# A change to a kernel

A Trainium2 kernel in Tile. Each change is traced through the code before it is run; then its result is given, and at the end why.

## The inputs

From the reference program:

~~~python
D_MODEL = 1024
BATCH = 1
SEQ = 512
DEPTH = 1
D_MIX = D_MODEL
D_ATTN = D_MIX // 2
D_LRU = D_MIX - D_ATTN
HEAD_DIM = 64
N_ATTN_HEADS = D_ATTN // HEAD_DIM
N_LRU_BLOCKS = 8
LRU_BLOCK = D_LRU // N_LRU_BLOCKS
CONV_WIDTH = 4
LRU_C = 8.0
Q_BLOCK = 128
N_GROUPS = 4
EXPERTS_PER_GROUP = 4
N_EXPERTS = N_GROUPS * EXPERTS_PER_GROUP
TOP_K_IN_GROUP = 2
D_EXPERT = D_MODEL // 2
LN_EPS = 1e-5
RMS_EPS = 1e-6
NEG_INF = -1e30
DEEPNORM_ALPHA = (2.0 * DEPTH) ** 0.25
DEEPNORM_BETA = (8.0 * DEPTH) ** -0.25
D_IN = 3 * D_ATTN + N_ATTN_HEADS + 2 * D_LRU
kernel_name = "fox_rglru_hmoe_adaln_deepnorm_block"
_first_inputs = setup_inputs
_narrow_inputs = setup_inputs
~~~

## The kernel

This version passes the check below. Parts that the changes do not touch are left out, as marked.

~~~python
from contextlib import ExitStack
import concourse.bass as bass
import concourse.tile as tile
from concourse import mybir
from concourse._compat import with_exitstack
from concourse.masks import make_identity
F32 = mybir.dt.float32
F32R = mybir.dt.float32r
BF = mybir.dt.bfloat16
I32 = mybir.dt.int32
AF = mybir.ActivationFunctionType
OP = mybir.AluOpType
AX = mybir.AxisListType
PSUM = bass.MemoryType.PSUM
DRAM = bass.MemoryType.DRAM
ET = mybir.EngineType
S = 512
D = 1024
NT = 4
NH = 8
NE = 16
DE = 512
NST = 2
CAPS = [128] * NST + [192, 160, 128, 112, 96, 96, 80, 80] + [64] * 6
XCAP = 64
SEQ = [0, 1, 10, 2, 4, 11, 3, 5, 12, 6, 7, 13, 8, 9, 14, 15]
NSLOT = 32
LOV = (1672,)
NPRE_ = 3
PG = (1,)
ALPHA = 2.0 ** 0.25
BIG = 8192
MAN = {ET.SP, ET.PE}
def TAIL(d):
    S, N, T, PV, oh, oe, L, SS, RT, RE, RL, UM, UMv, UA, UAv, SX = (d[k] for k in ("S_", "N_", "T_", "PV_", "oh", "oe", "L", "SS", "RT", "RE", "RL", "UM", "UMv", "UA", "UAv", "SX"))
    open_e3, ada11, ada2, ahead, pre_split, st = (d[k] for k in ("open_e3", "ada11", "ada2", "ahead", "pre_split", "st"))
    return [
        S[9], oh(3, 0), T[8], N[9], PV[7], oe(3, 0),
        S[10], oh(3, 1), T[9], N[10], PV[8], oe(3, 1), SS[2],
        oh(2, 0), L[3][0], T[10], PV[9], oe(2, 0), ada11,
        oh(2, 1), L[3][1], PV[10], SS[1], oe(2, 1), open_e3,
        oh(1, 0), L[3][2], L[2][0], SS[0], oe(1, 0), L[3][3], L[2][1], oh(1, 1), RT[3], oe(1, 1),
        RE[3], L[2][2], L[1][0], oh(0, 0), UM[3], RL[3], L[2][3], oe(0, 0), L[1][1], oh(0, 1), RT[2], RE[2],
        oe(0, 1), L[0][0], L[1][2], UA[3], L[0][1], RL[2], SX[3], UMv[2], L[0][2], L[1][3], UA[2], RT[1], RE[1],
        L[0][3], RT[0], RE[0], RL[1], UMv[1], UA[1], UM[0], SX[2], SX[1], ahead(3), ada2(11), UA[0],
        pre_split(0), pre_split(1), RL[0], SX[0],
    ]
@with_exitstack
def block_kernel(ctx, tc, x, c, w_ada, b_ada, w_in, b_f, conv_w, conv_b, w_rg, b_rg, w_ig, b_ig,
                 lru_lambda, g_attn, g_lru, w_out, ln1_g, ln1_b, w_grp, b_grp, w_exp, b_exp,
                 w_e_gate, w_e_up, w_e_down, ln2_g, ln2_b, out, dbg=None):
    nc = tc.nc
    V, A, G, T, SP = nc.vector, nc.scalar, nc.gpsimd, nc.tensor, nc.sync
    dbg = dbg or {}
    cnt = [0]
    def mark(n):
        if "_marks" in dbg:
            dbg["_marks"].append((nc.next_id(), n))
    def nm(p):
        cnt[0] += 1
        return f"{p}{cnt[0]}"
    cp = ctx.enter_context(tc.tile_pool(name="cp", bufs=1))
    tp = ctx.enter_context(tc.tile_pool(name="tp", bufs=10))
    sp_ = ctx.enter_context(tc.tile_pool(name="sp", bufs=4))
    pp = ctx.enter_context(tc.tile_pool(name="pp", bufs=8, space=PSUM))
    dp = ctx.enter_context(tc.tile_pool(name="dp", bufs=1, space=DRAM))
    ctx.enter_context(tc.manual_schedule(engines=MAN))
    def const(shape, dt, name):
        return cp.tile(shape, dt, name=name)
    def t2k(shape, dt=F32, name="t2k"):
        return tp.tile(shape, dt, tag="t2k", name=nm(name))
    def sm(shape, dt=F32, name="sm"):
        return sp_.tile(shape, dt, tag=name, name=nm(name))
    def ps(shape=(128, 512), dt=F32):
        return pp.tile(list(shape), dt, tag="ps", name=nm("ps"))
    def split(hi, lo, src):
        A.copy(hi, src)
        V.tensor_sub(lo, src, hi.bitcast(F32))
    def mm3(o, l, r, start, stop):
        T.matmul(o, l[0], r[0], start=start, stop=False)
        T.matmul(o, l[0], r[1], start=False, stop=False)
        T.matmul(o, l[1], r[0], start=False, stop=stop)
    def bcast_row(dram_row, n):
        return bass.AP(tensor=dram_row.tensor, offset=dram_row.offset, ap=[[0, 128], [1, n]])
    mark('constants')
    ident = const([128, 128], F32, "ident")
    make_identity(nc, ident)
    utri = t2k([128, 128], name="utri")
    G.memset(utri, 1.0)
    G.affine_select(utri, utri, pattern=[[1, 128]], compare_op=OP.is_gt, fill=0.0, base=0, channel_multiplier=-1)
    utrib = const([128, 128], BF, "utrib")
    V.tensor_copy(utrib, utri)
    onesb = const([128, 128], BF, "onesb")
    G.memset(onesb, 1.0)
    ones1 = const([128, 1], F32, "ones1")
    G.memset(ones1, 1.0)
    nhalf = const([128, 4], F32, "nhalf")
    G.memset(nhalf, -0.5)
    selp = const([128, 8], F32, "selp")
    V.tensor_add(selp, ident[:, 0:8], ident[:, 32:40])
    V.tensor_add(selp, selp, ident[:, 64:72])
    V.tensor_add(selp, selp, ident[:, 96:104])
    s4 = const([128, 1], F32, "s4")
    V.tensor_reduce(s4, ident[:, 0:97:32], axis=AX.X, op=OP.add)
    s5 = const([128, 128], F32, "s5")
    V.tensor_add(s5, s4.to_broadcast([128, 128]), ident[:, 1:2].to_broadcast([128, 128]))
    iota1 = t2k([128, 128], name="iota1")
    G.iota(iota1, pattern=[[1, 128]], base=1, channel_multiplier=0, allow_small_or_imprecise_dtypes=True)
    iota1b = const([128, 128], BF, "iota1b")
    V.tensor_copy(iota1b, iota1)
    cidx = const([128, NT, 2], BF, "cidx")
    G.iota(cidx[:, :, 0], pattern=[[0, NT]], base=0, channel_multiplier=1, allow_small_or_imprecise_dtypes=True)
    G.iota(cidx[:, :, 1], pattern=[[128, NT]], base=-BIG, channel_multiplier=0, allow_small_or_imprecise_dtypes=True)
    desc4 = const([128, 4], F32, "desc4")
    G.iota(desc4, pattern=[[-1, 4]], base=4, channel_multiplier=0, allow_small_or_imprecise_dtypes=True)
    desc16 = const([128, 16], F32, "desc16")
    G.iota(desc16, pattern=[[-1, 16]], base=16, channel_multiplier=0, allow_small_or_imprecise_dtypes=True)
    eio = const([128, 16], F32, "eio")
    G.iota(eio, pattern=[[1, 16]], base=0, channel_multiplier=0, allow_small_or_imprecise_dtypes=True)
    half = const([128, 1], F32, "half")
    V.tensor_single_scalar(half, ident[:, 0:1], 0.0, op=OP.mult)
    V.tensor_scalar(half[64:128], half[64:128], 1.0, None, op0=OP.add)
    keyb = const([128, 16], F32, "keyb")
    V.tensor_scalar(keyb, eio, -1.0, None, op0=OP.mult)
    for e in range(NST):
        V.tensor_scalar(keyb[:, e:e + 1], keyb[:, e:e + 1], 1e6 * (NST - e), None, op0=OP.add)
    NC_ = (S - min(CAPS)) // XCAP
    thr = const([128, 16, NC_], F32, "thr")
    p_ = 0
    while p_ < 16:
        n_ = 1
        while p_ + n_ < 16 and CAPS[p_ + n_] == CAPS[p_]:
            n_ += 1
        G.iota(thr[:, p_:p_ + n_, :], pattern=[[0, n_], [XCAP, NC_]], base=CAPS[p_], channel_multiplier=0,
               allow_small_or_imprecise_dtypes=True)
        p_ += n_
    mark('small parameters')
    c8 = t2k([8, 128], name="c8")
    SP.dma_start(c8, c.rearrange("o (k p) -> (o k) p", p=128))
    v64 = t2k([80, 128], name="v64")
    G.memset(v64[0:8], 0.0)
    A.dma_start(v64[8:24], b_ada[0, 0:2048].rearrange("(k p) -> k p", p=128))
    A.dma_start(v64[64:80], b_ada[0, 3072:5120].rearrange("(k p) -> k p", p=128))
    for r0, src in ((40, conv_b), (44, b_rg), (48, b_ig), (52, lru_lambda), (56, g_attn), (60, g_lru)):
        A.dma_start(v64[r0:r0 + 4], src.rearrange("o (k p) -> (o k) p", p=128))
# ... lines 146 to 151 left out
    ph = tc.alloc_tile_pool(name="ph", bufs=1, side="left")
    def m4(shape, dt, name="m4"):
        return ph.tile(shape, dt, tag="m4", bufs=6, name=nm(name))
    mh = [m4([128, 2, S], F32R, "mh") for _ in range(2)]
    ml = [m4([128, 2, S], F32R, "ml") for _ in range(2)]
    psel = tc.alloc_tile_pool(name="psel", bufs=1, side="left")
    identr = psel.tile([128, 128], F32R, name="identr")
# ... lines 159 to 162 left out
    mnegr = psel.tile([128, 128], F32R, name="mnegr")
    V.tensor_copy(mnegr, mneg)
    p0 = tc.alloc_tile_pool(name="p0", bufs=1, side="left")
    xt0 = [p0.tile([128, D], F32, name=f"x0{t}") for t in range(NT)]
    for t in range(NT):
        SP.dma_start(xt0[t], x[0, t * 128:(t + 1) * 128, :])
    rw = tc.alloc_tile_pool(name="rw", bufs=1, side="right")
    r1 = tc.alloc_tile_pool(name="r1", bufs=1, side="right")
    uh = r1.tile([128, 8, S], F32R, name="uh")
    ul = r1.tile([128, 8, S], F32R, name="ul")
    pz = tc.alloc_tile_pool(name="pz", bufs=1, side="right")
    NRW, NHL = 5, 4
    RAW = (rw, "raw", NRW)
    ring = [RAW] * NRW
    def raw(shape, name="raw", src=None):
        if src is None:
            src = ring[0]
            ring.append(ring.pop(0))
        pool, tag, n = src
        return pool.tile(shape, F32, tag=tag, bufs=n, name=nm(name))
    def hilo(shape):
        return (rw.tile(shape, F32R, tag="whi", bufs=NHL, name=nm("whi")),
                rw.tile(shape, F32R, tag="wlo", bufs=NHL, name=nm("wlo")))
# ... lines 186 to 198 left out
    hi_.__exit__(None, None, None)
    def ada_load(j, src=None):
        ws = []
        for kh in range(4):
            w = raw([128, 2, 512], "wa", src)
            SP.dma_start(w, w_ada[0, kh * 256:(kh + 1) * 256, j * 512:(j + 1) * 512].rearrange("(k p) n -> p k n", p=128))
            ws.append(w)
        return ws
    def ada_part(ws):
        mark("ada_part"+"-".join(str(z) for z in ()))
        p = ps()
        for k in range(8):
            kk = k % 4
            T.matmul(p[32 * kk:32 * kk + 32, :], cb[:, k, :], ws[k // 2][:, k % 2, :], start=k < 4, stop=k >= 4)
        part = t2k([128, 512], F32, "part")
        A.copy(part, p)
        return part
# ... lines 216 to 220 left out
    def ada_T(j, part):
        p = ps()
        for b in range(4):
            T.matmul(p[:, b:b + 1], part[:, b * 128:(b + 1) * 128], s4, start=True, stop=True)
        o, b0, dst, shift = (j % 2) * 4, *{0: (8, shT, True), 1: (16, sc1T, False), 3: (64, shfT, True), 4: (72, scfT, False)}[j // 2]
        if shift:
            V.tensor_add(dst[:, o:o + 4], p[:, 0:4], vt[:, b0 + o:b0 + o + 4])
        else:
            V.scalar_tensor_tensor(dst[:, o:o + 4], p[:, 0:4], 1.0, vt[:, b0 + o:b0 + o + 4], op0=OP.add, op1=OP.add)
    def rsqrt(dst, src, n=1):
        G.tensor_tensor(dst, src, nhalf[:, 0:n], op=OP.pow)
    def ln_stats(src):
        st = sm([128, 2, 6], name="st")
        for h in range(2):
            V.bn_stats(st[:, h, :], src[:, h * 512:(h + 1) * 512])
        mv = sm([128, 2], name="mv")
        V.bn_aggr(mv, st)
        ve = sm([128, 1], name="ve")
        V.tensor_scalar(ve, mv[:, 1:2], 1e-5, None, op0=OP.add)
        rs = sm([128, 1], name="rs")
        rsqrt(rs, ve)
        return mv[:, 0:1], rs
    mark('u = LN(x) * (1 + sc) +')
    xnT = p0.tile([128, 8, S], F32, name="xnT")
    def lnx(t):
        mark("lnx"+"-".join(str(z) for z in (t,)))
        mu, rs = ln_stats(xt0[t])
        V.tensor_scalar(xt0[t], xt0[t], mu, rs, op0=OP.subtract, op1=OP.mult)
        for g in range(2):
            p = ps([128, 4, 128])
            for b in range(4):
                T.transpose(p[:, b, :], xt0[t][:, (g * 4 + b) * 128:(g * 4 + b + 1) * 128], ident)
            (A.copy if g else V.tensor_copy)(xnT[:, g * 4:g * 4 + 4, t * 128:(t + 1) * 128], p)
    def win_load(c0):
        mark("win_load"+"-".join(str(z) for z in ()))
        r = raw([128, 8, 128], "wi")
        SP.dma_start(r, w_in[0, :, c0:c0 + 128].rearrange("(k p) n -> p k n", p=128))
        hl = hilo([128, 8, 128])
        A.copy(hl[0], r)
        (V if c0 in LOV else G if 1536 <= c0 else V).tensor_sub(hl[1], r, hl[0].bitcast(F32))
        return hl
# ... lines 262 to 266 left out
    def w_ahead():
        if len(whl) < len(wseq):
            whl.append(win_load(wseq[len(whl)]))
    pn = [0]
    def next_w():
        hl = whl[pn[0]]
        pn[0] += 1
        return hl
    u = (uh, ul)
    NPRE = NPRE_
    def u_half(g):
        for k in range(g * 4, g * 4 + 4):
            V.tensor_scalar(xnT[:, k, :], xnT[:, k, :], sc1T[:, k:k + 1], shT[:, k:k + 1], op0=OP.mult, op1=OP.add)
            A.copy(uh[:, k, :], xnT[:, k, :])
            (G if k in (5, 7) else V).tensor_sub(ul[:, k, :], xnT[:, k, :], uh[:, k, :].bitcast(F32))
    pre = []
    wf = p0.tile([128, 8, 32], F32, name="wf")
    A.dma_start(wf, w_in[0, :, 1536:1568].rearrange("(k p) n -> p k n", p=128))
    pfq = ps()
    def f_half(g):
        for k in range(4):
            T.matmul(pfq[32 * k:32 * k + 32, :], wf[:, g * 4 + k, :], xnT[:, g * 4 + k, :], start=g == 0, stop=g == 1)
    def proj_half(n, g):
        if g == 0:
            pre.append(ps())
        for k in range(g * 4, g * 4 + 4):
            mm3(pre[n], [w[:, k, :] for w in whl[n]], [w[:, k, :] for w in u], k == 0, k == 7)
    ws2 = ada_load(2, (pz, "pz", 4))
    ws0 = ada_load(0, RAW)
    w_ahead()
    ws3 = ada_load(3, (pz, "pz", 4))
    w_ahead()
    ws1 = ada_load(1, RAW)
    w_ahead()
    bdr = []
    for wsrc in (w_rg, w_ig):
# ... lines 303 to 307 left out
        bdr.append(r)
    part = ada_part(ws2)
    lnx(0)
    pst = ps()
# ... lines 312 to 316 left out
    lnx(3)
    part = ada_part(ws0)
    ada_T(0, part)
    u_half(0)
    f_half(0)
    proj_half(0, 0)
    ada_T(3, ada_part(ws3))
    ada_T(1, ada_part(ws1))
    u_half(1)
    for n in range(1, NPRE):
# ... lines 327 to 364 left out
    def proj():
        mark("proj"+"-".join(str(z) for z in ()))
        n = pn[0]
        hl = next_w()
        w_ahead()
        if n < NPRE:
            proj_half(n, 1)
            return pre[n]
        p = ps()
        for k in range(8):
            mm3(p, [w[:, k, :] for w in hl], [w[:, k, :] for w in u], k == 0, k == 7)
        return p
    rows = {}
    def ada_row1(j, src=None):
        part = ada_part(ada_load(j, src))
        G.dma_start(part[1:2, :], b_ada[0:1, j * 512:(j + 1) * 512])
        return part
    def ada_row2(j, part):
        mark("ada_row2"+"-".join(str(z) for z in (j,)))
        p = ps()
        T.matmul(p, s5, part, start=True, stop=True)
        o = slice((j % 2) * 512, (j % 2) * 512 + 512)
        if j < 6:
            V.tensor_scalar(gtm[:, o], p, 1.0, None, op0=OP.add)
        else:
            A.activation(gtf[:, o], p, AF.Identity, bias=1.0)
    gtm = psel.tile([128, D], F32, name="gtm")
    gtf = const([128, D], F32, "gtf")
    mark('fgate')
    sel = psel.tile([128, NH, 128], F32R, name="sel")
    V.tensor_copy(sel, selp.unsqueeze(2).to_broadcast([128, NH, 128]))
    ncum = psel.tile([128, S], F32R, name="ncum")
# ... lines 397 to 402 left out
    pl = tc.alloc_tile_pool(name="pl", bufs=1, side="left", reuse_waits="tile")
    bd = []
    def split_bd():
        for g, r in enumerate(bdr):
            hl = (pl.tile([128, 4, 128], F32R, name=f"bdh{g}"), pl.tile([128, 4, 128], F32R, name=f"bdl{g}"))
            split(hl[0], hl[1], r)
            bd.append(hl)
    la = pl.tile([128, 4, S], F32, name="la")
    lb = pl.tile([128, 4, S], F32, name="lb")
    lx = pl.tile([128, 4, S], F32, name="lx")
    def lru_conv(i, p):
        mark("lru_conv"+"-".join(str(z) for z in (i,)))
        xb = pl.tile([128, 3 + S], F32, tag="xb", bufs=2, name=nm("xb"))
# ... lines 416 to 432 left out
        A.activation(tr, pr, AF.Tanh, bias=hbr[:, i:i + 1], scale=0.5)
        ti = t2k([128, S], name="ti")
        A.activation(ti, pi, AF.Tanh, bias=hbr[:, 4 + i:5 + i], scale=0.5)
# ... lines 436 to 447 left out
        A.activation(fa, fa, AF.Ln, bias=1.0)
# ... lines 449 to 467 left out
    f_chain()
    parts = {}
    for i in range(2, 4):
        pg.append(proj())
        parts[2 + i] = ada_row1(2 + i)
    for i in range(4):
        A.activation(lb[:, i, :], lb[:, i, :], AF.Sqrt, scale=0.25)
# ... lines 475 to 485 left out
    def lru_ss():
        mark("lru_ss"+"-".join(str(z) for z in ()))
        for i in range(1, 4):
            G.tensor_add(lb[:, 0, :], lb[:, 0, :], lb[:, i, :])
        ssL = ps([128, 4])
        for t in range(NT):
            T.matmul(ssL[:, t:t + 1], lb[:, 0, t * 128:(t + 1) * 128], ones1, start=True, stop=True)
        V.tensor_scalar(rL, ssL, 1.0 / 512, 1e-6, op0=OP.mult, op1=OP.add)
        for t in range(NT):
            rsqrt(rL[:, t:t + 1], rL[:, t:t + 1])
# ... lines 496 to 498 left out
    def v_trans(g, vt_):
        mark("v_trans"+"-".join(str(z) for z in (g,)))
        p = ps([128, NT, 128])
        for t in range(NT):
            T.transpose(p[:, t, :], vt_[:, t * 128:(t + 1) * 128], ident)
        o = slice(g * 128, g * 128 + 128)
        split(vv[0][:, :, o], vv[1][:, :, o], p)
    for g in range(4):
        p = proj()
        if g == 1:
            lru_ss()
            pl.release()
            pa = tc.alloc_tile_pool(name="pa", bufs=1, side="left", reuse_waits="tile")
            vv = [pa.tile([128, NT, 512], F32R, name=f"v{j}") for j in range(2)]
# ... lines 513 to 517 left out
        if g < 2:
            ada_row2(4 + g, parts[4 + g])
        parts[6 + g] = ada_part(ada_load(6 + g))
        if g >= 2:
            ada_T(4 + g, parts[4 + g])
    qk = {}
    def qk_evac(i, n, p):
        mark("qk_evac"+"-".join(str(z) for z in (i,)))
        hl = [pa.tile([128, S], F32R, name=nm("qk")) for j in range(2)]
        if n == 0:
            A.mul(hl[0], p, 0.125)
            V.scalar_tensor_tensor(hl[1], p, 0.125, hl[0].bitcast(F32), op0=OP.mult, op1=OP.subtract)
        else:
            A.copy(hl[0], p)
            V.tensor_sub(hl[1], p, hl[0].bitcast(F32))
        qk[i, n] = hl
    qk_evac(0, 0, proj())
    v_trans(3, vT[3])
    ada_T(8, parts[8])
    qk_evac(0, 1, proj())
    ada_T(9, parts[9])
    scsh = dp.tile([2, D], F32, name="scsh")
    pst = ps()
    T.transpose(pst[0:16, 0:128], sfT, ident)
    sfr = t2k([16, 128], name="sfr")
    A.copy(sfr, pst[0:16, 0:128])
    G.dma_start(scsh.rearrange("a (k p) -> (a k) p", p=128), sfr)
    SP.dma_start(wr[:, :, 0:4], w_grp[0].rearrange("(k p) n -> p k n", p=128))
    SP.dma_start(wr[:, :, 4:20], w_exp[0].rearrange("(k p) n -> p k n", p=128))
    SP.dma_start(brow[:, 0:4], bcast_row(b_grp, 4))
    SP.dma_start(brow[:, 4:20], bcast_row(b_exp, 16))
    def fold_router():
        p = ps([128, 20])
        for k in range(8):
            T.matmul(p, shfT[:, k:k + 1].to_broadcast([128, 128]), wr[:, k, :], start=k == 0, stop=k == 7)
        V.tensor_add(brow, brow, p)
        V.tensor_mul(wr, wr, scfT.unsqueeze(2).to_broadcast([128, 8, 20]))
    st = {}
    def proj_chunks(i, n):
        def go(c):
            def f_():
                mark("proj_chunks"+"-".join(str(z) for z in (i,n,)))
                if c == 0:
                    st["hl"] = next_w()
                    w_ahead()
                    st["p"] = ps()
                hl, p = st["hl"], st["p"]
                for k in (2 * c, 2 * c + 1):
                    mm3(p, [w[:, k, :] for w in hl], [w[:, k, :] for w in u], k == 0, k == 7)
                if c == 3:
                    qk_evac(i, n, p)
            return f_
        return [go(c) for c in range(4)]
    def wo_raw(k):
        mark("wo_raw"+"-".join(str(z) for z in ()))
        r = raw([128, D], "wo", RAW)
        SP.dma_start(r, w_out[0, k * 128:(k + 1) * 128, :])
        (V if k % 2 else G).tensor_mul(r, r, gtm)
        return r
    def wo_fold(r, gcol):
        mark("wo_fold"+"-".join(str(z) for z in ()))
        hl = hilo([128, D])
        g = vt[:, gcol:gcol + 1]
        A.mul(hl[0], r, g)
        V.scalar_tensor_tensor(hl[1], r, g, hl[0].bitcast(F32), op0=OP.mult, op1=OP.subtract)
        return hl
    def load_wo(n, k0):
        def f_():
            st[n] = [wo_raw(k0 + k) for k in range(4)]
        return f_
    def fold_wo(n, gcol, ks):
        def f_():
            for k in ks:
                st[n][k] = wo_fold(st[n][k], gcol + k)
        return f_
    def open_e1():
        r1.release()
        st["e1"] = tc.alloc_tile_pool(name="e1", bufs=1, side="right", reuse_waits="tile")
        st["er"] = (st["e1"], "er", NE1)
        st["xt"] = [raw([128, D], "xt", st["er"]) for t in range(NT)]
        for t in range(NT):
            SP.dma_start(st["xt"][t], x[0, t * 128:(t + 1) * 128, :])
    def x_alpha(t):
        def f_():
            A.mul(X(t), X(t), ALPHA)
        return f_
    def X(t):
        return st["xt"][t]
    def lru_out(t, h):
        def f_():
            mark("lru_out"+"-".join(str(z) for z in (t,h,)))
            p = ps()
            for k in range(4):
                mm3(p, [m[k // 2][:, k % 2, t * 128:(t + 1) * 128] for m in (mh, ml)],
                    [w[:, h * 512:(h + 1) * 512] for w in st["woL"][k]], k == 0, k == 3)
            xs = X(t)[:, h * 512:(h + 1) * 512]
            return lambda: V.scalar_tensor_tensor(xs, p, rL[:, t:t + 1], xs, op0=OP.mult, op1=OP.add)
        return f_
    def ada1(j):
        def f_():
            parts[j] = ada_row1(j, st["er"])
        return f_
    def ada2(j):
        return lambda: ada_row2(j, parts[j])
    def load_rows():
        for n_, src in (("g1", ln1_g), ("b1", ln1_b), ("scf", scsh[1:2, :]), ("shf", scsh[0:1, :])):
            rowt[n_] = raw([128, D], n_, st["er"])
            SP.dma_start(rowt[n_], bcast_row(src, D))
    rowt = {}
    mark('expert weights')
    NE1, NE3, NE2 = 8, 8, 4
    wq = {}
    def e_src(e):
        for w in (w_e_gate, w_e_up):
            for g in range(4):
                if isinstance(e, int):
                    yield [128, 2, DE], w[0, e, g * 256:(g + 1) * 256, :].rearrange("(k p) n -> p k n", p=128)
                else:
                    yield [128, 2, DE], w[0, bass.ds(e, 1), g * 256:(g + 1) * 256, :].rearrange("o (k p) n -> p (o k) n", p=128)
        for g in range(4):
            if isinstance(e, int):
                yield [128, D], w_e_down[0, e, g * 128:(g + 1) * 128, :]
            else:
                yield [128, D], w_e_down[0, bass.ds(e, 1), g * 128:(g + 1) * 128, :].rearrange("o p n -> p (o n)")
    def e_split(r, eng=None):
        hl = hilo(list(r.shape))
        A.copy(hl[0], r)
        (eng or V).tensor_sub(hl[1], r, hl[0].bitcast(F32))
        return hl
    def e_load(e, n0=0, n1=12):
        mark("e_load"+"-".join(str(z) for z in ()))
        ws = []
        for shape, src in list(e_src(e))[n0:n1]:
            r = raw(shape, "er")
            SP.dma_start(r, src)
            ws.append(r)
        return ws
    mark('attention')
    u2d = dp.tile([S, D], F32, name="u2d")
    x2d = dp.tile([S, D], F32, name="x2d")
    lg = const([128, NT, 20], F32, "lg")
    rA = const([128, 4], F32, "rA")
    sqs, ats, prs, pts = {}, {}, {}, {}
    def n_pairs(qi):
        return (4, 2, 1, 1)[qi]
    def att_S(qi, i):
        mark("att_S"+"-".join(str(z) for z in (qi,i,)))
        ke, npr = (qi + 1) * 128, n_pairs(qi)
        qs = slice(qi * 128, ke)
        nmx = sm([128, 2, 4], name="nmx")
        ss = sm([128, 2, 4], name="ss")
        pr = [t2k([128, npr, ke], name="pr") for _ in range(2)]
        lg_ = [ps([128, npr, ke]) for _ in range(2)]
        for n in range(npr):
            for j in range(2):
                b = 64 * j
                o = lg_[j][:, n, :]
                ql = [q[b:b + 64, qs] for q in qk[i + n, 0]]
                kl = [k[b:b + 64, 0:ke] for k in qk[i + n, 1]]
                T.matmul(o, sel[b:b + 64, 2 * (i + n) + j, :], ncum[b:b + 64, 0:ke], start=True, stop=False)
                T.matmul(o, ql[0], kl[0], start=False, stop=False)
                T.matmul(o, ql[0], kl[1], start=False, stop=False)
                T.matmul(o, ql[1], kl[0], start=False, stop=False)
                T.matmul(lg_[j][:, n, qs], identr, mnegr, start=False, stop=True)
        for j in range(2):
            V.tensor_reduce(nmx[:, j, 0:npr], lg_[j], axis=AX.X, op=OP.max, negate=True)
        for n in range(npr):
            for j in range(2):
                A.activation(pr[j][:, n, :], lg_[j][:, n, :], AF.Exp, bias=nmx[:, j, n:n + 1], accum_out=ss[:, j, n:n + 1])
        prs[qi, i] = pr, ss
    def att_N(qi, i):
        mark("att_N"+"-".join(str(z) for z in (qi,i,)))
        pr, ss = prs[qi, i]
        rc = sm([128, 2, 4], name="rcs")
        npr = n_pairs(qi)
        V.reciprocal(rc[:, :, 0:npr], ss[:, :, 0:npr])
        for n in range(npr):
            for j in range(2):
                V.tensor_scalar(pr[j][:, n, :], pr[j][:, n, :], rc[:, j, n:n + 1], None, op0=OP.mult)
    def att_T(qi, i):
        mark("att_T"+"-".join(str(z) for z in (qi,i,)))
        pr = prs.pop((qi, i))[0]
        pts[qi, i] = []
        cols = [[(pr[j][:, q, :], kb) for j in range(2)] for q in range(n_pairs(qi)) for kb in range(qi + 1)]
        for k0 in range(0, len(cols), 2):
            cs = cols[k0:k0 + 2]
            p = ps([128, 2, 2, 128])
            for n, c in enumerate(cs):
                for j, (src, kb) in enumerate(c):
                    T.transpose(p[:, n, j, :], src[:, kb * 128:(kb + 1) * 128], ident)
            hl = [t2k([128, 2, 2, 128], F32R, "pt") for _ in range(2)]
            split(hl[0][:, 0:len(cs)], hl[1][:, 0:len(cs)], p[:, 0:len(cs)])
            pts[qi, i].append(hl)
    def att_PV(qi, i):
        mark("att_PV"+"-".join(str(z) for z in (qi,i,)))
        if i == 0:
            ats[qi] = m4([128, 2, 4, 128], F32R, "at")
            sqs[qi] = t2k([128, 4, 128], name="sq")
        npr = n_pairs(qi)
# ... lines 717 to 735 left out
    def att_ss(qi):
        mark("att_ss"+"-".join(str(z) for z in (qi,)))
        asq = ps([128, 1])
        for k in range(4):
            T.matmul(asq, sqs[qi][:, k, :], ones1, start=k == 0, stop=k == 3)
        V.tensor_scalar(rA[:, qi:qi + 1], asq, 1.0 / 512, 1e-6, op0=OP.mult, op1=OP.add)
        rsqrt(rA[:, qi:qi + 1], rA[:, qi:qi + 1])
# ... lines 743 to 750 left out
        A.activation(jk, src, AF.Square, bias=nmu, accum_out=vs)
# ... lines 752 to 756 left out
    def out_half(qi, h):
        def f_():
            mark("out_half"+"-".join(str(z) for z in (qi,h,)))
            p = ps()
            for k in range(4):
                mm3(p, (ats[qi][:, 0, k, :], ats[qi][:, 1, k, :]), [w[:, h * 512:(h + 1) * 512] for w in st["woA"][k]], k == 0, k == 3)
            xs = X(qi)[:, h * 512:(h + 1) * 512]
            osum[qi, h] = sm([128, 1], name=f"xsum{h}")
            return lambda: V.scalar_tensor_tensor(xs, p, rA[:, qi:qi + 1], xs, op0=OP.mult, op1=OP.add, accum_out=osum[qi, h])
        return f_
    def ln_sum(sums):
        nmu = sm([128, 1], name="nmu1")
        V.tensor_scalar(nmu, sums[0], sums[1], -1.0 / D, op0=OP.add, op1=OP.mult)
        return nmu
    def ln_sq(src, nmu):
        jk = t2k([128, D], BF, "jk")
        vs = sm([128, 1], name="vs1")
        A.activation(jk, src, AF.Square, bias=nmu, accum_out=vs)
        return vs
    def ln_rs(vs):
        rs = sm([128, 1], name="rs1")
        G.tensor_scalar(vs, vs, 1.0 / D, 1e-5, op0=OP.mult, op1=OP.add)
        rsqrt(rs, vs)
        return rs
    def out_ln(qi):
        mark("out_ln"+"-".join(str(z) for z in (qi,)))
        hs = [slice(h * 512, h * 512 + 512) for h in range(2)]
        d = {}
        def s1():
            nmu = ln_sum([osum[qi, 0], osum[qi, 1]])
            d["vs"] = ln_sq(X(qi), nmu)
            d["tmp"] = [t2k([128, 512], name="xg1") for _ in hs]
            for h, o in enumerate(hs):
                V.scalar_tensor_tensor(d["tmp"][h], X(qi)[:, o], nmu, rowt["g1"][:, o], op0=OP.add, op1=OP.mult)
            d["rs"] = ln_rs(d["vs"])
        def s2():
            d["s"] = [sm([128, 1], name=f"x1sum{h}") for h in range(2)]
            for h, o in enumerate(hs):
                V.scalar_tensor_tensor(X(qi)[:, o], d["tmp"][h], d["rs"], rowt["b1"][:, o], op0=OP.mult, op1=OP.add, accum_out=d["s"][h])
            if "x1" in dbg:
                G.dma_start(dbg["x1"][qi * 128:(qi + 1) * 128, :], X(qi))
        def s3():
            nmu = ln_sum(d["s"])
            d["vs"] = ln_sq(X(qi), nmu)
            d["rs"], d["nmu"] = ln_rs(d["vs"]), nmu
        def s4():
            u2s[qi] = m4([128, D], F32, "u2")
            for o in hs:
                V.tensor_scalar(u2s[qi][:, o], X(qi)[:, o], d["nmu"], d["rs"], op0=OP.add, op1=OP.mult)
        return [s1, s2, s3, s4]
    u2Ts = {}
    def route_T(qi):
        mark("route_T"+"-".join(str(z) for z in (qi,)))
        u2Ts[qi] = [ps([128, 4, 128]) for _ in range(2)]
        for b in range(8):
            T.transpose(u2Ts[qi][b // 4][:, b % 4, :], u2s[qi][:, b * 128:(b + 1) * 128], ident)
    def route_E(qi):
        for g in range(2):
            t = t2k([128, 4, 128], name="u2T")
            (V.tensor_copy if g and not qi else A.copy)(t, u2Ts[qi][g])
            u2Ts[qi][g] = t
    u2o = {}
    def u2_mul(qi, eng=None, dst=None):
        u2o[qi] = u2s[qi] if dst is None else dst
        (eng or G).tensor_mul(u2o[qi], u2s[qi], rowt["scf"])
    def u2_add(qi, eng=None):
        (eng or G).tensor_add(u2o[qi], u2o[qi], rowt["shf"])
        G.dma_start(u2d[qi * 128:(qi + 1) * 128, :], u2o[qi])
    def store_x(qi):
        A.mul(X(qi), X(qi), ALPHA)
        A.dma_start(x2d[qi * 128:(qi + 1) * 128, :], X(qi))
    ecol = const([16, 1], F32, "ecol")
    keybT = const([16, 1], F32, "keybT")
    def order_consts():
        G.iota(ecol, pattern=[[0, 1]], base=0, channel_multiplier=1, allow_small_or_imprecise_dtypes=True)
        G.tensor_scalar(keybT, ecol, -1.0, float(NST), op0=OP.mult, op1=OP.add)
        G.tensor_scalar(keybT, keybT, 0.0, 1e6, op0=OP.max, op1=OP.mult)
        G.tensor_sub(keybT, keybT, ecol)
    def route_L(qi):
        mark("route_L"+"-".join(str(z) for z in (qi,)))
        def f_():
            pl = ps([128, 20])
            for k in range(8):
                T.matmul(pl, u2Ts[qi][k // 4][:, k % 4, :], wr[:, k, :], start=k == 0, stop=k == 7)
            V.tensor_add(lg[:, qi, :], pl, brow)
        return f_
    queue = [(SEQ[0], k) for k in range(8)]
    for n, p in enumerate(SEQ):
        queue += [(q, k) for q in SEQ[n + 1:n + 2] for k in range(8)] + [(p, k) for k in range(8, 12)]
    eid = {p: p for p in range(NST)}
    def load_next(n=1):
        for _ in range(n):
            p, k = queue.pop(0)
            if p not in eid:
                eid[p] = SP.value_load(st["ordi"][0:1, p:p + 1], min_val=0, max_val=NE - 1)
            wq.setdefault(p, []).extend(e_load(eid[p], k, k + 1))
    def ahead(n):
        return lambda: load_next(n)
    def none():
        pass
    def ada11_load():
        st["w11"] = ada_load(11, RAW)
    def ada11():
        parts[11] = ada_part(st["w11"])
        A.dma_start(parts[11][1:2, :], b_ada[0:1, 11 * 512:12 * 512])
    L = {t: out_ln(t) for t in range(NT)}
    SS = [lambda t=t: att_ss(t) for t in range(NT)]
    fills = {
        3: [(proj_chunks(1, 0) + proj_chunks(1, 1), [], []),
            (proj_chunks(2, 0) + proj_chunks(2, 1) + [w_ahead, load_wo("woL", 4)], [], []),
            ([fold_wo("woL", 60, (0, 1))] + proj_chunks(3, 0) + [fold_wo("woL", 60, (2,))] + proj_chunks(3, 1),
             [open_e1, fold_wo("woL", 60, (3,))], []),
            ([], [x_alpha(0), lru_out(0, 0)], [])],
        2: [([lru_out(0, 1), load_wo("woA", 0), x_alpha(1)], [lru_out(1, 0)], []),
            ([x_alpha(2), x_alpha(3), lru_out(1, 1)], [lru_out(2, 0), ada1(10)], []),
            ([lru_out(2, 1), SS[3]], [lru_out(3, 0), load_rows], []),
            ([lru_out(3, 1)], [ada2(10), fold_router, fold_wo("woA", 56, range(4)), ada11_load], [])],
    }
    units = [(qi, i) for qi in (3, 2, 1, 0) for i in range(0, 4, n_pairs(qi))]
    ms = tc.manual_schedule(engines=MAN | {ET.Activation, ET.DVE, ET.Pool})
    ms.__enter__()
    order_consts()
    att_S(*units[0])
    att_N(*units[0])
    for n, (qi, i) in enumerate(units[:8]):
        post = []
        for f_ in fills[qi][i][0]:
            post.append(f_())
        att_S(*units[n + 1])
        for f_ in post:
            if f_:
                f_()
        post = []
        for f_ in fills[qi][i][1]:
            post.append(f_())
        for f_ in fills[qi][i][2]:
            f_()
        att_T(qi, i)
        att_N(*units[n + 1])
        if n:
            att_PV(*units[n - 1])
        for f_ in post:
            if f_:
                f_()
    mark('tail')
    S_, N_, T_, PV_ = ([lambda f=f, u=u: f(*u) for u in units] for f in (att_S, att_N, att_T, att_PV))
    OH = {(t, h): out_half(t, h) for t in range(NT) for h in range(2)}
    ev = {}
    def oh(t, h):
        def f_():
            ev[t, h] = OH[t, h]()
        return f_
    def oe(t, h):
        return lambda: ev.pop((t, h))()
    RT = [lambda t=t: route_T(t) for t in range(NT)]
    RE = [lambda t=t: route_E(t) for t in range(NT)]
    RL = [route_L(t) for t in range(NT)]
    UM = [lambda t=t: u2_mul(t, V if t < 1 else G, None if t else m4([128, D], F32, "u2o")) for t in range(NT)]
    UMv = [lambda t=t: u2_mul(t, V) for t in range(NT)]
    UA, UAv = ([lambda t=t, e=e: u2_add(t, e) for t in range(NT)] for e in (G, V))
    SX = [lambda t=t: store_x(t) for t in range(NT)]
    def open_e3():
        pa.release()
        psel.release()
        st["er3"] = tc.alloc_tile_pool(name="er3", bufs=1, side="left", reuse_waits="tile")
        st["e2p"] = tc.alloc_tile_pool(name="e2", bufs=1, side="left", reuse_waits="tile")
        st["xg"] = [st["e2p"].tile([128, D], F32, name=f"xg{j}") for j in range(3)]
        for t_ in st["xg"]:
            G.memset(t_, 0.0)
        ring[:] = [RAW] * NRW + [(st["er3"], "er3", NE3)] * NE3 + [(st["e2p"], "er2", NE2)] * NE2 + [st["er"]] * NE1
        load_next(17)
    hl0 = []
    def pre_split(g):
        return lambda: hl0.append(e_split(wq[0][g]))
    for f_ in TAIL(locals()):
        f_()
    er3, e2p, xg = st["er3"], st["e2p"], st["xg"]
    mark('routing')
    prt = tc.alloc_tile_pool(name="prt", bufs=1, side="right", reuse_waits="tile")
    def rt(shape, name, dt=F32):
        return prt.tile(shape, dt, name=nm(name))
    def bc(ap, shape, ax):
        return ap.unsqueeze(ax).to_broadcast(shape)
    gl = lg[:, :, 0:4]
    el = lg[:, :, 4:20]
    s44, s416 = [128, NT, 4], [128, NT, 16]
    gm = rt([128, NT], "gm")
    V.tensor_reduce(gm, gl, axis=AX.X, op=OP.max)
    def first_max(val, mx, shape, desc, name, op=OP.is_equal):
        eq = prt.tile(shape, F32, tag="fq", bufs=1, name=nm("fq"))
        V.tensor_tensor(eq, val, bc(mx, shape, 2), op=OP.is_ge)
        V.tensor_mul(eq, eq, bc(desc, shape, 1))
        fm_ = rt([128, NT], name + "m")
        V.tensor_reduce(fm_, eq, axis=AX.X, op=OP.max)
        oh = rt(shape, name + "o")
        V.tensor_tensor(oh, eq, bc(fm_, shape, 2), op=op)
        return oh
    other = first_max(gl, gm, s44, desc4, "g", OP.not_equal)
    em = rt(s416, "em")
    s444 = [128, NT, 4, 4]
    V.scalar_tensor_tensor(em.rearrange("p t (g j) -> p t g j", g=4), bc(other, s444, 3), -1e30,
                           el.rearrange("p t (g j) -> p t g j", g=4), op0=OP.mult, op1=OP.add)
    m1 = rt([128, NT], "m1")
    V.tensor_reduce(m1, em, axis=AX.X, op=OP.max)
    oh1 = first_max(em, m1, s416, desc16, "e1")
    em2 = rt(s416, "em2")
    V.scalar_tensor_tensor(em2, oh1, -3e30, em, op0=OP.mult, op1=OP.add)
    m2 = rt([128, NT], "m2")
    V.tensor_reduce(m2, em2, axis=AX.X, op=OP.max)
    oh2 = first_max(em2, m2, s416, desc16, "e2")
    mkb = rt(s416, "mkb", BF)
    V.tensor_add(mkb, oh1, oh2)
    ppos = ps([128, NT, 16])
    for t in range(NT):
        T.matmul(ppos[:, t, :], utrib, mkb[:, t, :], start=True, stop=t == 0)
        for t0 in range(t):
            T.matmul(ppos[:, t, :], onesb, mkb[:, t0, :], start=False, stop=t0 == t - 1)
    pcnt = ps([128, 16])
    for t in range(NT):
        T.matmul(pcnt, onesb, mkb[:, t, :], start=t == 0, stop=t == NT - 1)
    posb = rt(s416, "posb", BF)
    V.scalar_tensor_tensor(posb, ppos, 1.0, mkb, op0=OP.add, op1=OP.mult)
    def weights():
        gd = rt(s44, "gd")
        V.tensor_tensor(gd, gl, bc(gm, s44, 2), op=OP.subtract)
        gx = rt(s44, "gx")
        A.activation(gx, gd, AF.Exp)
        gw = rt([128, NT], "gw")
        V.tensor_reduce(gw, gx, axis=AX.X, op=OP.add)
        dd = rt([128, NT], "dd")
        V.tensor_sub(dd, m2, m1)
        A.activation(dd, dd, AF.Exp)
        den = rt([128, NT], "den")
        V.tensor_scalar(den, dd, 1.0, None, op0=OP.add)
        V.tensor_mul(den, den, gw)
        wk = [rt([128, NT], f"wk{k}") for k in range(2)]
        V.reciprocal(wk[0], den)
        V.tensor_mul(wk[1], wk[0], dd)
        wm = rt(s416, "wm")
        V.tensor_mul(wm, oh1, bc(wk[0], s416, 2))
        w2_ = rt(s416, "w2_")
        V.tensor_mul(w2_, oh2, bc(wk[1], s416, 2))
        V.tensor_add(wm, wm, w2_)
        return wm
    def weight_parts(w):
        wb = rt([128, NT, 16, 3], "wb", BF)
        r_ = rt(s416, "wr_")
        V.tensor_copy(wb[:, :, :, 0], w)
        V.tensor_sub(r_, w, wb[:, :, :, 0])
        V.tensor_copy(wb[:, :, :, 1], r_)
        V.tensor_sub(r_, r_, wb[:, :, :, 1])
        V.tensor_copy(wb[:, :, :, 2], r_)
        return wb
    pc = ps([16, 1])
    for t in range(NT):
        T.matmul(pc, mkb[:, t, :], onesb[:, 0:1], start=t == 0, stop=t == NT - 1)
    cntT = rt([16, 1], "cntT")
    pm = rt([16, 16], "pm")
    pos = rt(s416, "pos")
    def order():
        mark("order"+"-".join(str(z) for z in ()))
        V.tensor_copy(cntT, pc)
        keyT = rt([16, 1], "keyT")
        V.scalar_tensor_tensor(keyT, cntT, 16.0, keybT, op0=OP.mult, op1=OP.add)
        key = rt([16, 16], "key")
        V.scalar_tensor_tensor(key, pcnt[0:16, :], 16.0, keyb[0:16, :], op0=OP.mult, op1=OP.add)
        V.scalar_tensor_tensor(pos, ppos, 1.0, mkb, op0=OP.add, op1=OP.mult)
        rank = rt([16, 1], "rank")
        V.scalar_tensor_tensor(key, key, keyT, ones1[0:16, :].to_broadcast([16, 16]), op0=OP.is_gt, op1=OP.mult, accum_out=rank)
        V.tensor_scalar(pm, eio[0:16, :], rank, None, op0=OP.is_equal)
    def spread(col):
        p = ps([128, 16])
        T.matmul(p, col.to_broadcast([16, 128]), pm, start=True, stop=True)
        return p
    def by_expert(src):
        pT = ps([16, NT, 128])
        for t in range(NT):
            T.transpose(pT[:, t, :], src[:, t, :], ident)
        sT = t2k([16, NT, 128], name="sT")
        A.copy(sT, pT)
        return sT
    def by_position(sT):
        p = ps(s416)
        for t in range(NT):
            T.matmul(p[:, t, :], sT[:, t, :], pm, start=True, stop=True)
        return p
# ... lines 1043 to 1046 left out
    def ix_tile():
        return sp_.tile([128, 2], I32, tag="ixp", bufs=10, name=nm("ix"))
    def next_xg():
        gcount[0] += 1
        return xg[gcount[0] % 3]
    def idx_mm(oh):
        pi = ps([128, 1])
        for t in range(NT):
            for j in range(2):
                T.matmul(pi, oh[t], cidx[:, t, j:j + 1], start=t + j == 0, stop=t + j == NT)
        return pi
    def tok(dst, pi):
        V.tensor_scalar(dst, pi, float(BIG), None, op0=OP.add)
    def w_slots(oh, wt):
        pw = ps([128, 3])
        for t in range(NT):
            T.matmul(pw, oh[t], wt(t), start=t == 0, stop=t == NT - 1)
        w = sp_.tile([128, 1], F32, tag="wsl", bufs=10, name=nm("wsl"))
        V.tensor_reduce(w, pw, axis=AX.X, op=OP.add)
        return w
    def gather(g, ix, n):
        G.indirect_dma_start(out=g[0:n, :], out_offset=None, in_=u2d,
                             in_offset=bass.IndirectOffsetOnAxis(ap=ix[0:n, 0:1], axis=0),
                             bounds_check=S - 1, oob_is_err=False)
    def small_ix(pi):
        ix = ix_tile()
        c1 = sm([128, 1], name="c1")
        tok(c1, pi)
        V.tensor_copy(ix[:, 0:1], c1)
        V.scalar_tensor_tensor(ix[:, 1:2], c1, 2.0, half, op0=OP.mult, op1=OP.add)
        return ix
    def e_index(p):
        mark("e_index"+"-".join(str(z) for z in (p,)))
        res = []
        if CAPS[p] == 64:
            oh = t2k([128, NT, 2, 64], BF, "oh")
            V.tensor_tensor(oh, iota1b[:, 0:64].unsqueeze(1).unsqueeze(1).to_broadcast([128, NT, 2, 64]),
                            posb[:, :, p].unsqueeze(2).unsqueeze(2).to_broadcast([128, NT, 2, 64]), op=OP.is_equal)
            ohs = [oh[:, t, :, :].rearrange("p a b -> p (a b)") for t in range(NT)]
            ix = small_ix(idx_mm(ohs))
            g = next_xg()
            gather(g, ix, 64)
            return [(ix, g, ohs)]
        for c_ in range((CAPS[p] + 127) // 128):
            src = posb[:, :, p]
            if c_:
                src = sm([128, NT], BF, "posc")
                V.tensor_scalar(src, posf[0][:, :, p], -128.0 * c_, None, op0=OP.add)
            oh = t2k([128, NT, 128], BF, "oh")
            V.tensor_tensor(oh, bc(iota1b, [128, NT, 128], 1), bc(src, [128, NT, 128], 2), op=OP.is_equal)
            ohs = [oh[:, t, :] for t in range(NT)]
            ix = ix_tile()
            tok(ix[:, 0:1], idx_mm(ohs))
# ... lines 1100 to 1103 left out
    def e_w(p, gs, wb):
        return [w_slots(g[2], lambda t: wb[:, t, p, :]) for g in gs]
    def e_xt(p, gs):
        mark("e_xt"+"-".join(str(z) for z in (p,)))
# ... lines 1108 to 1126 left out
    def small_half(ws, xT, w0):
        p = ps([128, 256])
        for k in range(8):
            for h in range(2):
                T.matmul(p[64 * h:64 * h + 64, :], xT[:, k, :], ws[w0 + k // 2][:, k % 2, h * 256:(h + 1) * 256],
                         start=k == 0, stop=k == 7)
        return p
    def small_ht(hh):
        pt = ps([128, 2, 128])
        for j in range(2):
            T.transpose(pt[:, j, :], hh[:, j * 128:(j + 1) * 128], ident)
        hT = t2k([128, 2, 128], name="xhT")
        A.copy(hT, pt)
        return hT
    def small_down(ws, hT, ix, w):
        py = ps()
        for k in range(4):
            for h in range(2):
                T.matmul(py[64 * h:64 * h + 64, :], hT[:, k % 2, (k // 2) * 64:(k // 2) * 64 + 64],
                         ws[8 + k][:, h * 512:(h + 1) * 512], start=k == 0, stop=k == 3)
        y = m4([128, 512], F32, "yx")
        for h in range(2):
            r = slice(64 * h, 64 * h + 64)
            V.scalar_tensor_tensor(y[r, :], py[r, :], w[r, :], gtf[r, h * 512:(h + 1) * 512], op0=OP.mult, op1=OP.mult)
        G.indirect_dma_start(out=x2h, out_offset=bass.IndirectOffsetOnAxis(ap=ix[:, 1:2], axis=0), in_=y, in_offset=None,
                             bounds_check=2 * S - 1, oob_is_err=False, compute_op=OP.add)
    def e_half(p, xT, w0):
        mark("e_half"+"-".join(str(z) for z in (p,)))
        if CAPS[p] == 64:
            return [small_half(wq[p], xT[0], w0)]
        acc = [ps() for _ in xT]
        for g in range(4):
            hl = hl0[g] if (p, w0) == (0, 0) and g < len(hl0) else e_split(wq[p][w0 + g], G if g in PG else None)
            for o, xc_ in zip(acc, xT):
                for kk in range(2):
                    k = g * 2 + kk
                    mm3(o, [a[:, k, :] for a in xc_], [a[:, kk, :] for a in hl], k == 0, k == 7)
        return acc
    def e_act(pgs, pus):
        mark("e_act"+"-".join(str(z) for z in ()))
        res = []
        for pg, pu in zip(pgs, pus):
            n = pg.shape[1]
            sg = t2k([128, n], name="sg")
            A.activation(sg, pg, AF.Silu)
            V.tensor_mul(sg, sg, pu)
            res.append(sg)
        return res
# ... lines 1175 to 1216 left out
    pord = spread(ecol)
    st["ordi"] = ordi = rt([128, 16], "ordi", I32)
    V.tensor_copy(ordi, pord)
    pposP = by_position(posT)
# ... lines 1221 to 1229 left out
    for n, p in enumerate(SEQ):
        nxt = SEQ[n + 1] if n + 1 < NE else None
        lst = SEQ[n - 1]
        while len(wq.get(p, ())) < 12:
            load_next()
        pg = e_half(p, xT, 0)
        if n == 0:
# ... lines 1237 to 1253 left out
        if n == 1:
# ... lines 1255 to 1259 left out
            NF = 16 * NC_
# ... lines 1261 to 1272 left out
    for src in (ln2_g, ln2_b):
        pool, tag, n = ring.pop(0)
        rowt2.append(pool.tile([128, D], F32, tag=tag, bufs=n, name=nm("row2")))
        SP.dma_start(rowt2[-1], bcast_row(src, D))
    g2, b2 = rowt2
    nlp = nc.values_load(nxs[0:1, 0:1], min_val=0, max_val=NSLOT)
    with tc.For_i(0, nlp, 1) as it:
# ... lines 1280 to 1302 left out
        for j in range(3):
            V.tensor_copy(xw[:, :, j], xr)
            if j < 2:
                V.tensor_sub(xr, xr, xw[:, :, j])
        oh = t2k([128, NT, 2, 64], BF, "xoh")
        V.tensor_tensor(oh, iota1b[:, 0:64].unsqueeze(1).unsqueeze(1).to_broadcast([128, NT, 2, 64]),
                        xp.unsqueeze(2).unsqueeze(2).to_broadcast([128, NT, 2, 64]), op=OP.is_equal)
        ohs = [oh[:, t, :, :].rearrange("p a b -> p (a b)") for t in range(NT)]
        ix = small_ix(idx_mm(ohs))
        w = w_slots(ohs, lambda t: xw[:, t, :])
        gather(xgx, ix, 64)
        xTx = e_xt(NE - 1, [(ix, xgx, ohs)])[0]
# ... lines 1315 to 1322 left out
    def fin1(t):
        mark("fin1"+"-".join(str(z) for z in (t,)))
        nmu = sm([128, 1], name="nmu2")
        jk = t2k([128, D], BF, "jk")
        A.activation(jk, ys[t], AF.Identity, scale=-1.0 / D, accum_out=nmu)
        vs = ln_sq(ys[t], nmu)
        for o in hs:
            V.scalar_tensor_tensor(ys[t][:, o], ys[t][:, o], nmu, g2[:, o], op0=OP.add, op1=OP.mult)
        return ln_rs(vs)
    def fin2(t, rs):
        mark("fin2"+"-".join(str(z) for z in (t,)))
        y = ys[t]
        for o in hs:
            V.scalar_tensor_tensor(y[:, o], y[:, o], rs, b2[:, o], op0=OP.mult, op1=OP.add)
            SP.dma_start(out[0, t * 128:(t + 1) * 128, o], y[:, o])
# ... lines 1338 to 1342 left out
    fin2(NT - 1, fs[NT - 1])
    e2p.release()
    er3.release()
    ph.release()
    prt.release()
    st["e1"].release()
    rw.release()
_INS = ["x", "c", "w_ada", "b_ada", "w_in", "b_f", "conv_w", "conv_b", "w_rg", "b_rg", "w_ig", "b_ig", "lru_lambda",
        "g_attn", "g_lru", "w_out", "ln1_g", "ln1_b", "w_grp", "b_grp", "w_exp", "b_exp", "w_e_gate", "w_e_up",
        "w_e_down", "ln2_g", "ln2_b"]
_OUTS = [((1, S, D), "float32")]
def kernel(**inputs):
# ... lines 1355 to 1359 left out
    for name in _INS:
        a = _np.ascontiguousarray(inputs[name])
        arrays[f"in_{name}_dram"] = a
        args.append(nc.dram_tensor(f"in_{name}_dram", a.shape, mybir.dt.from_np(a.dtype), kind="ExternalInput").ap())
    for i, (shape, dtype) in enumerate(_OUTS):
        dt = mybir.dt.from_np(_np.dtype(dtype))
        args.append(nc.dram_tensor(f"out_{i}_dram", shape, dt, kind="ExternalOutput").ap())
# ... lines 1367 to 1371 left out
~~~

## The check

Each version is built for the chip and then run in the instruction-level simulator with its race detector on. The run must end, and the outputs must be finite and agree with the reference within bounds. A version can fail by a data race, a semaphore race, a deadlock, NaN or inf, wrong values, a read of memory that it has not written, or a refusal by the build. The simulator fills memory that was never written with NaN and refuses most reads of bytes that still belong to an earlier tile. Tile gives a tile its slot at its first write; tiles of one tag take their slots in the order in which the code first writes them, while other ready work may be reordered; a deadlock over slots is found when the kernel is built.

## Change 1, to the kernel above

~~~diff
--- before.py
+++ after.py
@@ -33,17 +33,17 @@
 MAN = {ET.SP, ET.PE}
 def TAIL(d):
     S, N, T, PV, oh, oe, L, SS, RT, RE, RL, UM, UMv, UA, UAv, SX = (d[k] for k in ("S_", "N_", "T_", "PV_", "oh", "oe", "L", "SS", "RT", "RE", "RL", "UM", "UMv", "UA", "UAv", "SX"))
-    open_e3, ada11, ada2, ahead, pre_split, st = (d[k] for k in ("open_e3", "ada11", "ada2", "ahead", "pre_split", "st"))
+    open_e3, ada1, ada2, ahead, pre_split = (d[k] for k in ("open_e3", "ada1", "ada2", "ahead", "pre_split"))
     return [
         S[9], oh(3, 0), T[8], N[9], PV[7], oe(3, 0),
         S[10], oh(3, 1), T[9], N[10], PV[8], oe(3, 1), SS[2],
-        oh(2, 0), L[3][0], T[10], PV[9], oe(2, 0), ada11,
+        oh(2, 0), L[3][0], T[10], PV[9], oe(2, 0),
         oh(2, 1), L[3][1], PV[10], SS[1], oe(2, 1), open_e3,
         oh(1, 0), L[3][2], L[2][0], SS[0], oe(1, 0), L[3][3], L[2][1], oh(1, 1), RT[3], oe(1, 1),
         RE[3], L[2][2], L[1][0], oh(0, 0), UM[3], RL[3], L[2][3], oe(0, 0), L[1][1], oh(0, 1), RT[2], RE[2],
-        oe(0, 1), L[0][0], L[1][2], UA[3], L[0][1], RL[2], SX[3], UMv[2], L[0][2], L[1][3], UA[2], RT[1], RE[1],
-        L[0][3], RT[0], RE[0], RL[1], UMv[1], UA[1], UM[0], SX[2], SX[1], ahead(3), ada2(11), UA[0],
-        pre_split(0), pre_split(1), RL[0], SX[0],
+        ada1(10), ada1(11), ahead(9), oe(0, 1), L[0][0], L[1][2], UA[3], L[0][1], RL[2], SX[3], UMv[2], L[0][2], L[1][3], UA[2], RT[1], RE[1],
+        L[0][3], ada2(10), RT[0], ada2(11), RE[0], RL[1], UMv[1], UA[1], UM[0], SX[2], SX[1], ahead(3), RL[0], UA[0],
+        pre_split(0), pre_split(1), SX[0],
     ]
 @with_exitstack
 def block_kernel(ctx, tc, x, c, w_ada, b_ada, w_in, b_f, conv_w, conv_b, w_rg, b_rg, w_ig, b_ig,
@@ -613,12 +613,6 @@
             xs = X(t)[:, h * 512:(h + 1) * 512]
             return lambda: V.scalar_tensor_tensor(xs, p, rL[:, t:t + 1], xs, op0=OP.mult, op1=OP.add)
         return f_
-    def ada1(j):
-        def f_():
-            parts[j] = ada_row1(j, st["er"])
-        return f_
-    def ada2(j):
-        return lambda: ada_row2(j, parts[j])
     def load_rows():
         for n_, src in (("g1", ln1_g), ("b1", ln1_b), ("scf", scsh[1:2, :]), ("shf", scsh[0:1, :])):
             rowt[n_] = raw([128, D], n_, st["er"])
@@ -856,9 +850,13 @@
         pass
     def ada11_load():
         st["w11"] = ada_load(11, RAW)
-    def ada11():
-        parts[11] = ada_part(st["w11"])
-        A.dma_start(parts[11][1:2, :], b_ada[0:1, 11 * 512:12 * 512])
+    def ada1(j):
+        def f_():
+            parts[j] = ada_part(st[f"w{j}"])
+            A.dma_start(parts[j][1:2, :], b_ada[0:1, j * 512:(j + 1) * 512])
+        return f_
+    def ada2(j):
+        return lambda: ada_row2(j, parts[j])
     L = {t: out_ln(t) for t in range(NT)}
     SS = [lambda t=t: att_ss(t) for t in range(NT)]
     fills = {
@@ -868,9 +866,9 @@
              [open_e1, fold_wo("woL", 60, (3,))], []),
             ([], [x_alpha(0), lru_out(0, 0)], [])],
         2: [([lru_out(0, 1), load_wo("woA", 0), x_alpha(1)], [lru_out(1, 0)], []),
-            ([x_alpha(2), x_alpha(3), lru_out(1, 1)], [lru_out(2, 0), ada1(10)], []),
+            ([x_alpha(2), x_alpha(3), lru_out(1, 1)], [lru_out(2, 0)], []),
             ([lru_out(2, 1), SS[3]], [lru_out(3, 0), load_rows], []),
-            ([lru_out(3, 1)], [ada2(10), fold_router, fold_wo("woA", 56, range(4)), ada11_load], [])],
+            ([lru_out(3, 1)], [fold_router, fold_wo("woA", 56, range(4)), ada11_load], [])],
     }
     units = [(qi, i) for qi in (3, 2, 1, 0) for i in range(0, 4, n_pairs(qi))]
     ms = tc.manual_schedule(engines=MAN | {ET.Activation, ET.DVE, ET.Pool})
@@ -923,8 +921,9 @@
         st["xg"] = [st["e2p"].tile([128, D], F32, name=f"xg{j}") for j in range(3)]
         for t_ in st["xg"]:
             G.memset(t_, 0.0)
-        ring[:] = [RAW] * NRW + [(st["er3"], "er3", NE3)] * NE3 + [(st["e2p"], "er2", NE2)] * NE2 + [st["er"]] * NE1
-        load_next(17)
+        st["w10"] = ada_load(10, (st["e2p"], "er2", NE2))
+        ring[:] = [(st["er3"], "er3", NE3)] * NE3 + [RAW] * NRW + [(st["e2p"], "er2", NE2)] * NE2 + [st["er"]] * NE1
+        load_next(8)
     hl0 = []
     def pre_split(g):
         return lambda: hl0.append(e_split(wq[0][g]))
~~~

### Trace

1. The hunks, in order.
- TAIL names: `ada11` and `st` go, `ada1` comes.
- TAIL order: `ada11` is dropped. `ada1(10), ada1(11), ahead(9)` enter after `RE[2]`. `ada2(10)` and `ada2(11)` sit around `RT[0]`. `RL[0]` moves ahead of `UA[0]`. This touches tags "ps" (8), "t2k" (10), "raw" (5), "er3" (8), "er2" (4), "er" (8), and `gtf`.
- The old `ada1` and `ada2` are removed.
- The new `ada1(j)` reads `st["w10"]` or `st["w11"]`, with the bias DMA on `A`. `ada2` is unchanged.
- `fills[2]` loses `ada1(10)` and `ada2(10)`.
- `open_e3` loads `w10` into "er2", the ring starts with "er3", and `load_next(17)` becomes `load_next(8)`.

2. Names. `ada1` and `ada2` are defined before `fills` and before `TAIL(locals())`. `st["w11"]` is set by `ada11_load` in `fills[2][3]` and `st["w10"]` by `open_e3`; both precede `ada1(10)`. `ada_load(10, src)` passes `src`, so the ring does not turn. Its tiles are [128, 2, 512] fp32, 4 KiB per partition, the size of the expert tiles of "er2". Space does not grow. The bias DMA is fp32 to fp32 without a cast, legal on the ACT queue.

3. Ring walk, with `MAN` putting SP in program order. Can a load wait for a slot whose reader comes later?
- `open_e3`: `w10` takes er2 slots 0-3, all fresh. `load_next(8)` pops (0,0)..(0,7) into the 8 fresh er3 slots.
- `ahead(9)`: `SEQ[1]` = 1, so it pops (1,0)..(1,7) and (0,8). The first five go to RAW, whose five slots last held one `woA` tile (read by `fold_wo("woA", ...)`) and four `w11` tiles. The next four go to er2, held by `w10`.
- The readers of `w10` and `w11` are the matmuls of `ada_part`, traced just before `ahead(9)`. Those matmuls need no later SP DMA.
- `ahead(3)`: (0,9)..(0,11) go to "er". That ring has seen 4 `xt` and 4 `rowt` tiles, 8 in all, where the old code also had four `wa` tiles. All 8 slots are taken in both versions, since `xt` and `rowt` were both live before. The three loads wait for `X` tiles, last read by `store_x`. `SX[3], SX[2], SX[1]` precede `ahead(3)`. If a slot must come from `X(0)`, the load waits for `SX[0]`, an ACT multiply and an ACT DMA that need nothing from SP. This closes.
- The total is 8+9+3 = 20 loads, against 17+3 = 20 before, and expert 10's `value_load` is not reached in either. `wq[0][0]` and `wq[0][1]` exist for `pre_split`.

4. PSUM, 8 slots. At `ada1(10)` the live tile is `oh(0,1)`'s `p`, read by `oe(0,1)`. The `RT[2]` pair was read by `RE[2]`. Two more tiles are each read by `A.copy(part, p)` at once. At `ada2(11)` the `RT[0]` pair is live plus one tile. The count stays at three or below. In `ada_part`, `start=k < 4` opens four groups in quadrants `32*kk`. The Trainium skill, "PSUM — Partial Sum Buffer", says groups in different quadrants of one bank are independent.

5. `gtf`. `ada_row2(10)` writes columns 0:512 and `ada_row2(11)` columns 512:1024. The printed reader is `small_down`, after the tail, so both halves are written first. `s5` and `gtf` are in `cp`, which outlives `psel.release()`. `part[1:2]` is written by the DMA after `A.copy(part, p)`, a write-after-write on one tile that Tile tracks. `e_down` is left out.

6. "t2k", 10 slots: `part10` and `part11` now live across many allocations. The state before `ada1(10)`:
- `RE[3]`: two `u2T`, read by `RL[3]`, free.
- `L[2][2]`: `jk`, free after its activation.
- `L[1][0]`: `jk` and two `xg1`. The `xg1` pair is read by `L[1][1]`, which precedes `RE[2]`, so it is free.
- `RE[2]`: two `u2T`, live until `RL[2]`.
- The sq tiles were read by `SS[0]` to `SS[3]`, and the `pt` tiles by `PV[10]`. `att_PV` is partly left out.

The first writes from there, with the live count:

| Item | New tiles | Freed | Live after |
|---|---|---|---|
| RE[2] | u2T ×2 | none | 2 |
| ada1(10), ada1(11) | part ×2 | none | 4 |
| L[0][0] | jk, xg1 ×2 | jk | 6 |
| L[1][2] | jk | jk | 6 |
| L[0][1], RL[2] | none | xg1 ×2, u2T ×2 | 2 |
| L[0][2] | jk | jk | 2 |
| RE[1] | u2T ×2 | none | 4 |
| ada2(10), ada2(11) | none | part ×2 | 2 |
| RE[0] | u2T ×2 | none | 4 |

The peak is 7 of 10.

7. Would a strict rotation over slots deadlock? Tiles written after `part10` and before `ada2(10)`: `part11` (1), jk (2), xg1 (3, 4), jk (5), jk (6), u2T (7, 8). `L[0][3]` writes to "m4". The ninth and tenth are `RE[0]`'s pair. The tenth takes `part10`'s slot, and its reader `ada2(10)` is traced earlier, on PE before `RT[0]`. The tenth after `part11` comes after the tail, since `pre_split` uses `hilo`, and `ada2(11)` is done by then. Looking back, `RE[2]`'s first tile is reused ten writes later: u2T, part, part, jk, xg1, xg1, jk, jk, then `RE[1]`'s pair as ninth and tenth. `RL[2]` precedes `RE[1]`. Every reuse follows its last reader in program order, with little margin: `ada2(10)` sits just before the point where rotation would need the slot.

8. Removed items. The old `ada1(10)` held four "er" tiles and a `part` in the attention loop, and the old `ada11` held a `part` through most of the tail. Removing them lowers "t2k" pressure in attention. The `w11` tiles hold four RAW slots longer, until `ada1(11)`. Between `ada11_load` and `ahead(9)` no printed line draws from RAW, because `load_next(8)` now takes er3 only. That is what the ring reorder supplies.

9. `RL[0]` before `UA[0]`. `route_L` reads `u2Ts[0]` from `RE[0]`, already traced, along with `wr` and `brow`, which `fold_router` wrote earlier. `UM[0]` writes a separate `u2o` tile. There is no dependence on `UA[0]`.

10. The expert loop. After 20 loads the ring holds 5 "er", then 8 er3, 5 RAW, 4 er2, 3 "er". It has the same 25 entries as before, with er3 and RAW swapped. Load 21 onward takes 5 "er" slots: `X(0)` and four `rowt` tiles, all last read in the tail. Load 26 returns to er3 and waits for load 1, (0,0), read by `pre_split(0)`. Under a strict rotation every later load would reuse the slot of the load 25 earlier, the same distance as before, so live sets are likely unchanged. The rest of that loop is left out.

11. Weighing. No race, unwritten read or illegal operand was found, and the values of `gtf` are unchanged. The riskiest new access is `ahead(9)` overwriting the RAW and er2 slots on the in-order SP queue. It is closed by `ada1(10), ada1(11)` standing before it. Next is the long life of `part10` in "t2k", closed by `ada2(10)` preceding `RE[0]`. A slot deadlock at build is the remaining risk. The forecast is a pass.

Verdict before the run: it passes the check (chance of passing: 80 in 100).

### Result

The version passed the check.

## Why change 1 passed

A near version deadlocked:

~~~text
DeadlockException: Deadlock detected!
Tile g1404_2099 (needed by I-2100, InstDMACopy from kernel.py::619) is waiting for a slot of tag 'er' of pool 'e1' (bufs=8); all of that tag's slots are held by wa381_1998, wa382_2000, wa383_2002, wa384_2004, xt324_1720, xt325_1721, xt326_1722, xt327_1723.
If the tiles on a line above must be live at the same time, raise bufs= for their tag or give some of them another tag.
  line 1367, in kernel: with tile.TileContext(nc) as tc:
~~~

From that version to this one:

~~~diff
--- before.py
+++ after.py
@@ -42,5 +42,5 @@
         oh(1, 0), L[3][2], L[2][0], SS[0], oe(1, 0), L[3][3], L[2][1], oh(1, 1), RT[3], oe(1, 1),
         RE[3], L[2][2], L[1][0], oh(0, 0), UM[3], RL[3], L[2][3], oe(0, 0), L[1][1], oh(0, 1), RT[2], RE[2],
-        ada1(10), ada1(11), ahead(5), oe(0, 1), L[0][0], L[1][2], UA[3], L[0][1], RL[2], SX[3], UMv[2], L[0][2], L[1][3], UA[2], RT[1], RE[1],
+        ada1(10), ada1(11), ahead(9), oe(0, 1), L[0][0], L[1][2], UA[3], L[0][1], RL[2], SX[3], UMv[2], L[0][2], L[1][3], UA[2], RT[1], RE[1],
         L[0][3], ada2(10), RT[0], ada2(11), RE[0], RL[1], UMv[1], UA[1], UM[0], SX[2], SX[1], ahead(3), RL[0], UA[0],
         pre_split(0), pre_split(1), SX[0],
@@ -849,6 +849,4 @@
     def none():
         pass
-    def ada10_load():
-        st["w10"] = ada_load(10, st["er"])
     def ada11_load():
         st["w11"] = ada_load(11, RAW)
@@ -869,5 +867,5 @@
             ([], [x_alpha(0), lru_out(0, 0)], [])],
         2: [([lru_out(0, 1), load_wo("woA", 0), x_alpha(1)], [lru_out(1, 0)], []),
-            ([x_alpha(2), x_alpha(3), lru_out(1, 1)], [lru_out(2, 0), ada10_load], []),
+            ([x_alpha(2), x_alpha(3), lru_out(1, 1)], [lru_out(2, 0)], []),
             ([lru_out(2, 1), SS[3]], [lru_out(3, 0), load_rows], []),
             ([lru_out(3, 1)], [fold_router, fold_wo("woA", 56, range(4)), ada11_load], [])],
@@ -924,6 +922,7 @@
         for t_ in st["xg"]:
             G.memset(t_, 0.0)
-        ring[:] = [(st["er3"], "er3", NE3)] * NE3 + [(st["e2p"], "er2", NE2)] * NE2 + [RAW] * NRW + [st["er"]] * NE1
-        load_next(12)
+        st["w10"] = ada_load(10, (st["e2p"], "er2", NE2))
+        ring[:] = [(st["er3"], "er3", NE3)] * NE3 + [RAW] * NRW + [(st["e2p"], "er2", NE2)] * NE2 + [st["er"]] * NE1
+        load_next(8)
     hl0 = []
     def pre_split(g):
~~~

The change moves the reader of `w10`, `ada1(10)`, into the tail, so its four `wa` tiles need a tag that can spare them until then. The deciding line is `st["w10"] = ada_load(10, (st["e2p"], "er2", NE2))` in `open_e3`: four tiles in four fresh "er2" slots, read by `ada_part` before the ring reaches "er2".

The near version loaded them with `ada_load(10, st["er"])` in `fills[2][1]`. Tag "er" has 8 slots. The message lists four `wa` and four `xt` tiles as holders, and `g1404_2099`, the `g1` tile of `load_rows`, as the waiter. The cycle follows from the code:
- `L[3][0]` reads `rowt["g1"]`.
- `RT[3]` needs `L[3][3]`.
- PE runs in program order, so the matmuls of `ada1(10)` stand behind `RT[3]`.
- The `xt` tiles live until `store_x`, which also follows `g1`.

The rule comes from the message and the code: tiles of one tag that must be live together cannot exceed `bufs`. Here 4 + 4 + 1 = 9 exceeds 8. The build found the deadlock, so no program reached a chip.

The original kernel also put these `wa` tiles in "er", but `ada_row1` read them at once, before `load_rows`. In this version "er" holds 4 `xt` and 4 `rowt` tiles, exactly 8. A chip run: not run.

The trace in hindsight. Step 3 decided it: `w10` in fresh "er2" slots and "er" at exactly 8 tiles. Step 11 did not name that placement as the main risk.

One false statement, in step 3: "The three loads wait for `X` tiles". The last readers of `g1`, `b1` and `scf` are `L[0][0]`, `L[0][1]` and `UM[0]`, all before `ahead(3)`. Six "er" tiles have their last reader traced by then: those three, `X(3)`, `X(2)` and `X(1)`. Step 10's "`X(0)` and four `rowt` tiles" rests on that and is a guess.

Steps 5, 6 and 10 leaned on left-out lines (`e_down`, `att_PV`, the expert loop). The result settles the open doubt: the build found no slot deadlock.

To carry over. When the reader of a loaded tile moves later, list every tile of its tag already live at the load or first written between the load and the new reader, and count the live ones, the loaded tiles included, against `bufs`. If one of them must wait for a slot, check that nothing ahead of the moved reader on an in-order engine depends on it.
